# A change to a kernel

A Trainium2 kernel in raw Bass. Each change is traced through the code before it is run; then its result is given, and at the end why.

## The inputs

From the reference program:

~~~python
D_MODEL = 1024
BATCH = 1
SEQ = 1024
DEPTH = 1
DEC_BATCH = 1
DEC_SEQ = 256
PAST_LEN = 128
HEAD_DIM = 64
N_HEADS = 8
N_KV_HEADS = 2
GQ = N_HEADS // N_KV_HEADS
Q_DIM = N_HEADS * HEAD_DIM
KV_DIM = N_KV_HEADS * HEAD_DIM
WINDOW = 128
BLK = 128
N_BUCKETS = 32
MAX_DISTANCE = 128
D_INNER = 1024
SSD_HEAD_DIM = 64
N_SSD_HEADS = D_INNER // SSD_HEAD_DIM
N_SSD_GROUPS = 2
HPG = N_SSD_HEADS // N_SSD_GROUPS
D_STATE = 64
CHUNK = 128
CONV_WIDTH = 5
CONV_PAD = CONV_WIDTH // 2
BC_DIM = N_SSD_GROUPS * D_STATE
CONV_DIM = D_INNER + 2 * BC_DIM
N_EGROUPS = 4
EXPERTS_PER_GROUP = 4
N_EXPERTS = N_EGROUPS * EXPERTS_PER_GROUP
TOP_K_INNER = 2
D_EXPERT = 256
PLE_DIM = 256
EPS = 1e-6
SPLIT_SIZES = [Q_DIM, KV_DIM, KV_DIM, D_INNER, CONV_DIM, N_SSD_HEADS, N_SSD_HEADS, D_MODEL, D_MODEL]
IN_COLS = int(sum(SPLIT_SIZES))
SPLITS = [int(s) for s in np.cumsum(SPLIT_SIZES)[:-1]]
kernel_name = "hybrid_swa_ssd_hmoe_encoder"
~~~

The reference program's inputs, by name, type and shape:

~~~text
x_prompt: float32 [1, 1024, 1024]
x_sample: float32 [1, 256, 1024]
p_prompt: float32 [1, 1, 1024, 256]
p_sample: float32 [1, 1, 256, 256]
g_mix: float32 [1, 1024]
w_in: float32 [1, 1024, 5152]
rel_bias: float32 [32, 8]
attn_sink: float32 [1, 8]
w_attn_out: float32 [1, 512, 1024]
conv_w: float32 [1, 5, 1280]
conv_b: float32 [1, 1280]
a_log_f: float32 [1, 16]
a_log_b: float32 [1, 16]
dt_bias_f: float32 [1, 16]
dt_bias_b: float32 [1, 16]
d_skip: float32 [1, 16]
ssd_norm_g: float32 [1, 1024]
w_ssd_out: float32 [1, 1024, 1024]
w_out: float32 [1, 1024, 1024]
g_ffn: float32 [1, 1024]
router_g: float32 [1, 1024, 4]
router_g_b: float32 [1, 4]
router_e: float32 [1, 1024, 16]
router_e_b: float32 [1, 16]
w_gate_up: float32 [1, 16, 1024, 512]
w_down: float32 [1, 16, 256, 1024]
g_ple: float32 [1, 1024]
w_ple_gate: float32 [1, 1024, 1024]
w_ple_proj: float32 [1, 256, 1024]
g_final: float32 [1024]
~~~

## The kernel

This version passes the check below. Parts that the changes do not touch are left out, as marked.

~~~python
from contextlib import ExitStack
import numpy as np
import concourse.bass as bass
from concourse import mybir
F32 = mybir.dt.float32
F32R = mybir.dt.float32r
I32 = mybir.dt.int32
U32 = mybir.dt.uint32
ALU = mybir.AluOpType
ACT = mybir.ActivationFunctionType
AX = mybir.AxisListType
ds = bass.ds
P = 128
D = 1024
SEQS = (1024, 256)
T = sum(SEQS)
NT = T // P
KT = D // P
# ... lines 19 to 27 left out
N_SSD = 16
SSD_HEAD = 64
HPG = 8
# ... lines 31 to 42 left out
U_Z = U_REST + 22
U_AO = U_Z + 8
U_SO = U_AO + 4
# ... lines 46 to 82 left out
        self.used = []
        self.const = self.at("const", [P, N_CONST], F32, O_CONST)
    def at(self, name, shape, dtype, offset):
        return self.nc.alloc_sbuf_tensor_at(name, shape, dtype, offset=offset)
    def sems(self, ctx, *names):
        made = [self.nc.alloc_semaphore(n) for n in names]
        self.used.extend(made)
        return made
# ... lines 91 to 94 left out
        self.used = []
O_CONST = 16512
O_KEEP = O_CONST + 3872
O_W = O_KEEP + 4256
O_SSD = O_W + 9 * 4096
O_R1 = O_W + 12 * 4096
O_R2 = O_R1 + 20 * 4096
O_ST = O_R2 + 11 * 4096
O_X = O_ST + 20000
def weight_ring(k, tag):
    raw = k.at(f"wraw_{tag}", [P, 2, 1024], F32, O_W)
    hi = k.at(f"whi_{tag}", [P, 2, 1024], F32R, O_W + 2 * 4096)
    lo = k.at(f"wlo_{tag}", [P, 2, 1024], F32R, O_W + 4 * 4096)
    return raw, hi, lo
def split_pair(k, tag, ktiles=KT, offset=O_R1):
    hi = k.at(f"hi_{tag}", [P, ktiles, T], F32R, offset)
    lo = k.at(f"lo_{tag}", [P, ktiles, T], F32R, offset + ktiles * T * 4)
# ... lines 112 to 114 left out
def warm_up(pe, k, bank, count):
    ident = k.const[:, C_ID:C_ID + P]
    for _ in range(count):
        pe.matmul(bank.rearrange("p (a n) -> p a n", a=4), ident, ident.unsqueeze(1).to_broadcast([P, 4, P]),
                  start=True, stop=True)
class ResidentUnits:
    def __init__(self, k, tag, base, more, n_units=8, offset=O_W):
        self.k, self.base, self.n = k, base, n_units
        at = [offset + 4096 * j for j in range(12)] + list(more)
        self.raw = [k.at(f"{tag}_raw{n}", [P, 1024], F32, at[2 * n]) for n in range(n_units)]
        self.lo = [k.at(f"{tag}_lo{n}", [P, 1024], F32R, at[2 * n]) for n in range(n_units)]
        self.hi = [k.at(f"{tag}_hi{n}", [P, 1024], F32R, at[2 * n + 1]) for n in range(n_units)]
        self.w_in = k.sems(None, *(f"{tag}_w_in{n}" for n in range(n_units)))
        self.w_hi, self.w_lo_even, self.w_lo_odd = k.sems(None, f"{tag}_w_hi", f"{tag}_w_lo_even", f"{tag}_w_lo_odd")
# ... lines 129 to 144 left out
        block = ctx.enter_context(nc.Block())
        @block.sync
        def _(sp):
            sp.dma_start(k.const[:, :], d["consts"]).then_inc(loaded, 16)
            sp.wait_ge(loaded, 16)
class TileNorm:
    def __init__(self, k, tag, gain, o_gain, o_stats):
        self.gain = gain
# ... lines 153 to 155 left out
        self.g_in, self.half_set, self.squared, self.scaled, self.rstd, self.normed = k.sems(
            None, *(f"{tag}_{n}" for n in ("g_in", "half_set", "squared", "scaled", "rstd", "normed")))
# ... lines 158 to 176 left out
def pe_channel_tile(pe, out, whi, wlo, hi, lo, ktiles):
    cols = [(0, 512), (512, 512), (1024, 256)]
    for kk in range(ktiles):
        for w, h in ((whi, hi), (whi, lo), (wlo, hi)):
            for n, (c, size) in enumerate(cols):
                mm = pe.matmul(out[:, n, 0:size], w[:, kk, :], h[:, kk, c:c + size],
                               start=(kk == 0 and w is whi and h is hi), stop=(kk == ktiles - 1 and w is wlo))
    return mm
# ... lines 185 to 187 left out
        raw, whi, wlo = ring
# ... lines 189 to 194 left out
        gp = [ctx.enter_context(nc.psum_tensor(f"xbc_p{s}", [P, 3, 512], F32)) for s in range(2)]
        tb = [ctx.enter_context(nc.psum_tensor(f"xbc_t{s}", [P, 4, P], F32)) for s in range(2)]
        w_in = k.sems(ctx, "xbc_w_in0", "xbc_w_in1")
        w_hi, w_lo, mm_done, padded, conv_step, conv_read, silu_done, turned, tok_copied = k.sems(
            ctx, "xbc_w_hi", "xbc_w_lo", "xbc_mm", "xbc_padded", "xbc_conv_step", "xbc_conv_read", "xbc_silu",
            "xbc_turned", "xbc_tok")
        cw_in, pads = k.sems(ctx, "cw_in", "xbc_pads")
        stored = k.sems(ctx, "xbc_stored0", "xbc_stored1")
# ... lines 203 to 207 left out
        block = ctx.enter_context(nc.Block())
# ... lines 209 to 218 left out
            def store(c, s):
                sp.wait_ge(tok_copied, 3 * c + 6)
                sp.dma_start(xtok[:, :, ds(c * P, P)], xt[:, s, :, :]).then_inc(stored[s], 16)
# ... lines 222 to 243 left out
            def split(c, s, n):
                act.wait_ge(w_in[s], 16 * n)
                act.wait_ge(mm_done, c + 1)
                act.activation(whi[:, s, :], raw[:, s, :], ACT.Copy).then_inc(w_hi, 1)
# ... lines 248 to 279 left out
        def _(pool):
            pool.memset(xpad[:, :, :], 0.0).then_inc(pads, 1)
            pool.sem_inc(w_lo, 2)
            with pool.Fori(0, (12 + EARLY) // 2) as i:
                for s in range(2):
                    pool.wait_ge(w_hi, 2 * i + s + 1)
                    pool.tensor_tensor(wlo[:, s, :], raw[:, s, :], whi[:, s, :].bitcast(F32), ALU.subtract).then_inc(w_lo, 1)
# ... lines 287 to 369 left out
        self.rows = k.at("dec_rows", [P, 2, T], F32, offset)
# ... lines 371 to 451 left out
        for bank, at, mask, rhs in ((0, 0, C_GT, f), (0, 160, C_LT, b), (1, 0, C_ONE, q.dta[:, :, :])):
# ... lines 453 to 485 left out
        self.part = k.at("sst_part", [P, 512], F32, o_w + 8704)
        self.run = [k.at(f"sst_run{s}", [P, D], F32, o_run + 4096 * s) for s in range(2)]
        self.x_in = [k.sems(None, f"sst_x_in{n}0", f"sst_x_in{n}1") for n in range(2)]
        self.run_stored = k.sems(None, "sst_stored0", "sst_stored1")
        self.free, self.scaled, self.mm, self.step, self.carried = k.sems(
            None, *(f"sst_{n}" for n in ("free", "scaled", "mm", "step", "carried")))
# ... lines 492 to 535 left out
    def store(self, act, s):
        act.wait_ge(self.carried, 2 * s + 2)
        for n in range(2):
            to, rows = self.chunk(n, s) + (1 if n == 0 else -1), slice(n * 64, (n + 1) * 64)
            act.dma_start(self.k.d["states"][to, rows, :], self.run[s % 2][rows, :]).then_inc(self.run_stored[s % 2], 16)
# ... lines 541 to 590 left out
def stage_project_rest(k, hi, lo, q, ring):
    nc, d = k.nc, k.d
    n_tiles = 22 - EARLY
    with ExitStack() as ctx:
        raw, whi, wlo = ring
        got = k.at("rest_out", [P, 2, T], F32, O_ST)
        spare = [ctx.enter_context(nc.psum_tensor(f"rest_spare{n}", [P, 512], F32)) for n in range(2)]
        decays = Decays(k, q, spare, O_ST + 10240)
        tables = BiasTables(k, spare, decays.rows_read, O_ST + 20736, O_W + 6 * 4096)
        states = States(k, q, spare, O_ST + 10240)
        FIRST = 9
        gp = [ctx.enter_context(nc.psum_tensor(f"rest_p{s}", [P, 3, 512], F32)) for s in range(2)]
        w_in = k.sems(ctx, "rest_w_in0", "rest_w_in1")
        stored = k.sems(ctx, "rest_stored0", "rest_stored1")
        w_hi, w_lo, mm_done, copied = k.sems(ctx, "rest_w_hi", "rest_w_lo", "rest_mm", "rest_copied")
        block = ctx.enter_context(nc.Block())
# ... lines 607 to 614 left out
            def store(c, s):
                sp.wait_ge(copied, c + 3)
                sp.dma_start(d["rest"][ds((c + EARLY) * P, P), :], got[:, s, :]).then_inc(stored[s], 16)
# ... lines 618 to 640 left out
            def split(c, s, n):
                act.wait_ge(w_in[s], 16 * n)
                act.wait_ge(mm_done, c + 1)
                act.activation(whi[:, s, :], raw[:, s, :], ACT.Copy).then_inc(w_hi, 1)
# ... lines 645 to 669 left out
        def _(pool):
            pool.sem_inc(w_lo, 4)
            def rest(c, s):
                pool.wait_ge(w_hi, c + 1)
                pool.tensor_tensor(wlo[:, s, :], raw[:, s, :], whi[:, s, :].bitcast(F32), ALU.subtract).then_inc(w_lo, 1)
            rest(2, 0)
            rest(3, 1)
            tables.pool_line(pool)
            with pool.Fori(2, n_tiles // 2) as i:
                for s in range(2):
                    rest(2 * i + s, s)
        @block.vector
        def _(dve):
            tables.vector_ones(dve)
            decays.vector(dve)
            tables.vector(dve, states.free)
            states.scale(dve, 0)
            for s in range(states.STEPS):
                states.carry(dve, s)
                if s + 1 < states.STEPS:
                    states.scale(dve, s + 1)
# ... lines 691 to 716 left out
def pe_token_tile(pe, out, hi, lo, t, w, c, ktiles=KT):
# ... lines 718 to 723 left out
        mm = pe.matmul(out, lo[:, kk, :], w.hi[n][:, half], start=False, stop=(kk == ktiles - 1))
    return mm
def stage_norm_project_z(k, hi, lo):
# ... lines 727 to 729 left out
    with ExitStack() as ctx:
# ... lines 731 to 744 left out
        stored = k.sems(ctx, *(f"z_stored{s}" for s in range(4)))
        x_in = k.sems(ctx, "z_x_in0", "z_x_in1")
# ... lines 747 to 750 left out
        block = ctx.enter_context(nc.Block())
        @block.sync
        def _(sp):
# ... lines 754 to 757 left out
            def store(n):
                g, c = TILES[n]
                t0, m = GROUPS[g]
                sp.wait_ge(silued, n + 1)
                sp.dma_start(d["zch"][t0:t0 + m, :, c * P:(c + 1) * P].rearrange("t p i -> p t i"),
                             zt[:, n % 4, 0:m * P].rearrange("p (t i) -> p t i", t=m)).then_inc(stored[n % 4], 16)
# ... lines 764 to 777 left out
        def _(act):
# ... lines 779 to 785 left out
            def split(t):
                act.wait_ge(turned, t + 1)
                act.activation(of_tile(hi, t), tp, ACT.Copy).then_inc(hi_s, 1)
# ... lines 789 to 869 left out
        def _(dve):
# ... lines 871 to 877 left out
            def rest(t):
# ... lines 879 to 897 left out
def stage_attention(k, att_hi, att_lo, ring):
    nc, d = k.nc, k.d
    UNITS = 2 * NT
    with ExitStack() as ctx:
# ... lines 902 to 931 left out
        next_raw, next_hi, next_lo = ring
        next_in, next_split = k.sems(ctx, "att_next_in", "att_next_split")
        block = ctx.enter_context(nc.Block())
# ... lines 935 to 951 left out
        def _(pool):
            pool.memset(ks[:, :, :], 0.0).then_inc(v_zero, 1)
            pool.memset(vn[:, :, :, :], 0.0).then_inc(v_zero, 1)
            pool.wait_ge(v_zero, 2)
            pool.memset(vn[:, :, :, HEAD:HEAD + 1], 1.0).then_inc(ones_set, 1)
            for s in range(2):
                pool.wait_ge(next_in, 32)
                pool.tensor_copy(next_hi[:, s, :], next_raw[:, s, :]).then_inc(next_split, 1)
                pool.wait_ge(next_split, s + 1)
                pool.tensor_tensor(next_lo[:, s, :], next_raw[:, s, :], next_hi[:, s, :].bitcast(F32), ALU.subtract)
# ... lines 962 to 1019 left out
        def _(act):
# ... lines 1021 to 1034 left out
            def split(n):
                act.wait_ge(att_turned, n + 1)
                act.activation(att_hi[:, :, n * P:(n + 1) * P], ap_[:, :, :], ACT.Copy).then_inc(att_hi_s, 1)
# ... lines 1038 to 1048 left out
        def _(dve):
# ... lines 1050 to 1081 left out
            def rest(n):
                dve.wait_ge(att_hi_s, n + 1)
                dve.tensor_tensor(att_lo[:, :, n * P:(n + 1) * P], ap_[:, :, :], att_hi[:, :, n * P:(n + 1) * P].bitcast(F32),
                                  ALU.subtract).then_inc(att_lo_s, 1)
            stats(0)
            dve.wait_ge(ones_set, 1)
# ... lines 1088 to 1093 left out
            for u in range(2, UNITS):
                scale(u - 2)
                stats(u)
                if u % 2 and u >= 5:
                    rest((u - 5) // 2)
            scale(UNITS - 2)
# ... lines 1100 to 1224 stand in the diff
    if True:
        raw, whi, wlo = ring
        gate = [k.at(f"so_gate{s}", [P, T], F32, O_ST + s * 5120) for s in range(2)]
        other = [k.at(f"so_other{s}", [P, T], F32, O_ST + 2 * 5120 + s * 5120) for s in range(2)]
        prod = [k.at(f"so_prod{s}", [P, T], F32, O_W + 6 * 4096 + s * 5120) for s in range(2)]
        gp = [ctx.enter_context(nc.psum_tensor(f"so_p{s}", [P, 3, 512], F32)) for s in range(2)]
        w_in = k.sems(ctx, f"so_w_in0", f"so_w_in1")
        g_in = k.sems(ctx, f"so_g_in0", f"so_g_in1")
        w_hi, w_lo, mm_done, sig, used, prod_done = k.sems(
            ctx, *(f"so_{n}" for n in ("w_hi", "w_lo", "mm", "sig", "used", "prod")))
        @block.sync
        def _(sp):
            def load_gate(c):
                if c < 2:
                    sp.wait_ge(y_lo_done, 2 * NT)
                else:
                    sp.wait_ge(used, c - 1)
                sp.dma_start(gate[c % 2][:, :], d["rest"][(14 + c) * P:(15 + c) * P, :]).then_inc(g_in[c % 2], 16)
                sp.dma_start(other[c % 2][:, :], d["mix_a"][c * P:(c + 1) * P, :]).then_inc(g_in[c % 2], 16)
            load_gate(0)
            load_gate(1)
            for u in range(2, KT):
                sp.wait_ge(mm_done, u - 1)
                sp.wait_ge(w_lo, max(u - 3, 0))
                sp.dma_start(raw[:, u % 2, :], d["units"][U_SO + u]).then_inc(w_in[u % 2], 16)
                load_gate(u)
        @block.scalar
        def _(act):
            act.preload_act_table(ACT.Sigmoid)
            for c in range(KT):
                act.wait_ge(g_in[c % 2], 32 * (c // 2 + 1))
                act.activation(gate[c % 2][:, :], gate[c % 2][:, :], ACT.Sigmoid).then_inc(sig, 1)
                if c + 2 < KT:
                    u = c + 2
                    act.wait_ge(w_in[u % 2], 16 * (u // 2))
                    act.wait_ge(mm_done, u - 1)
                    act.activation(whi[:, u % 2, :], raw[:, u % 2, :], ACT.Copy).then_inc(w_hi, 1)
        @block.gpsimd
        def _(pool):
            for u in range(2, KT):
                pool.wait_ge(w_hi, u - 1)
                pool.tensor_tensor(wlo[:, u % 2, :], raw[:, u % 2, :], whi[:, u % 2, :].bitcast(F32), ALU.subtract).then_inc(w_lo, 1)
        @block.tensor
        def _(pe):
            pe.wait_ge(next_split, 4)
            for u in range(KT):
                w, wl = (x[:, u % 2, :].rearrange("p (k c) -> p k c", k=KT) for x in (whi, wlo))
                if u >= 2:
                    pe.wait_ge(w_lo, u - 1)
                    pe.wait_ge(used, u - 1)
                    pe_channel_tile(pe, gp[u % 2], w, wl, hi, lo, KT).then_inc(mm_done, 1)
                    continue
                for n, (c, size, units) in enumerate(TOKENS):
                    if u == 0:
                        pe.wait_ge(y_lo_done, units)
# ... lines 1280 to 1283 left out
                mm.then_inc(mm_done, 1)
        @block.vector
        def _(dve):
            for c in range(KT):
                s = c % 2
                dve.wait_ge(sig, c + 1)
                dve.wait_ge(mm_done, c + 1)
                if c >= 2:
                    dve.wait_ge(used, c - 1)
                dve.tensor_tensor(prod[s][:, 0:1024].rearrange("p (a n) -> p a n", a=2), gp[s][:, 0:2, :],
                                  gate[s][:, 0:1024].rearrange("p (a n) -> p a n", a=2), ALU.mult).then_inc(prod_done, 1)
# ... lines 1295 to 1301 stand in the diff
        o_far = [O_R2]
        def tile(name, shape, dtype=F32):
            x = k.at("scan_" + name, shape, dtype, o_far[0])
# ... lines 1305 to 1336 stand in the diff
                 "c_ready", "m_used", "y_done", "gated", "squared", "ms_done", "logged", "rstd", "normed", "hi_done", "lo_done")
        (par_in, shut_set, ones_set, di_set, eps_set, seg_done, exped, cb_done, cb_ready, m_ready, c_ready, m_used, y_done, gated,
         squared, ms_done, logged, rstd, normed, hi_done, lo_done) = k.sems(ctx, *(f"scan_{n}" for n in names))
        ident = k.const[:, C_ID:C_ID + P]
        def ways(t):
            return [n for n in range(2) if not (n == 0 and t in (0, QB)) and not (n == 1 and t in (QB - 1, NT - 1))]
        def part(t):
            n = ways(t)
            return slice(64 * n[0], 64 * n[-1] + 64)
        def e_loads(t):
# ... lines 1347 to 1390 stand in the diff
                pool.memset(ar[s][:, :, :], 1.0).then_inc(ones_set, 1)
                pool.memset(br[s][:, :, :], 1.0).then_inc(ones_set, 1)
            pool.memset(eps[:, :], EPS).then_inc(eps_set, 1)
            pool.wait_ge(par_in, 32)
            pool.tensor_tensor(di[:, :, :], ident.unsqueeze(1).to_broadcast([P, N_SSD, P]), per_head(dsk[:, :], P), ALU.mult
                               ).then_inc(di_set, 1)
            pool.wait_ge(next_in, 32)
            for n in range(2):
                pool.tensor_copy(next_hi[:, n, :], next_raw[:, n, :]).then_inc(next_split, 1)
                pool.wait_ge(next_split, 2 * n + 1)
                pool.tensor_tensor(next_lo[:, n, :], next_raw[:, n, :], next_hi[:, n, :].bitcast(F32), ALU.subtract
                                   ).then_inc(next_split, 1)
        @block.tensor
        def _(pe):
            def sums(w):
# ... lines 1406 to 1408 left out
                if g == 0:
                    pe.wait_ge(row_in[s], 128 * (t // 2 + 1))
# ... lines 1411 to 1414 left out
                for c in range(4):
                    for r in range(4):
                        rows = slice(32 * r, 32 * r + 2)
# ... lines 1418 to 1420 left out
            def cb(w):
                t, g, s = w // 2, w % 2, w // 2 % 2
                if g == 0:
                    pe.wait_ge(bc_in[s], 64 * (t // 2 + 1))
                if w:
                    pe.wait_ge(cb_ready, w)
                pe.matmul(cm[:, 0:P], bt[s][:, g, :], cc[s][0:64, g, :], start=True, stop=True).then_inc(cb_done, 1)
            def apply(w):
# ... lines 1429 to 1433 left out
                if w >= 2:
                    pe.wait_ge(gated, w - 1)
# ... lines 1436 to 1442 left out
                pe.wait_ge(c_ready, w + 1)
# ... lines 1444 to 1448 left out
                for c in range(4):
# ... lines 1450 to 1454 left out
                    mm.then_inc(m_used, 1)
            def mean(w):
                pe.wait_ge(squared, w + 1)
                if w:
                    pe.wait_ge(logged, w)
                for c in range(4):
# ... lines 1461 to 1469 stand in the diff
                    cb(w + 1)
                apply(w)
                if w:
                    mean(w - 1)
            mean(UNITS - 1)
        @block.scalar
        def _(act):
            act.preload_act_table_set("natural_log_exp_and_others")
            act.activation(idr[:, :], ident, ACT.Copy)
            act.activation(shut[:, :, :], k.const[:, C_GT:C_GT + 2 * P].rearrange("p (a n) -> p a n", a=2), ACT.Copy, scale=NEG
                           ).then_inc(shut_set, 1)
            def exp(w, c):
                act.wait_ge(seg_done, w + 1)
                if w >= 2:
                    act.wait_ge(m_used, 4 * (w - 2) + c + 1)
                act.activation(mx[(4 * w + c) % 8][:, :, :], seg[:, :, c * P:(c + 1) * P], ACT.Exp).then_inc(exped, 1)
            def square(w):
                act.wait_ge(gated, w + 1)
# ... lines 1488 to 1499 left out
            def split(w):
                t, g = w // 2, w % 2
                act.wait_ge(normed, w + 1)
                act.activation(y_hi[:, 4 * g:4 * g + 4, t * P:(t + 1) * P], v[:, :, :], ACT.Copy).then_inc(hi_done, 1)
# ... lines 1504 to 1525 left out
        def _(dve):
            def carried_c(w):
# ... lines 1528 to 1533 left out
                dve.tensor_tensor(cs[g][part(t), :, :], es[g][part(t), :, :],
                                  cc[s][part(t), g, :].unsqueeze(1).to_broadcast([64 * len(ways(t)), HPG, P]), ALU.mult
                                  ).then_inc(c_ready, 1)
            def weigh(w, c):
# ... lines 1538 to 1541 left out
                dve.tensor_tensor(m, m, cb_s[w % 2][:, :].unsqueeze(1).to_broadcast([P, 4, P]), ALU.mult).then_inc(m_ready, 1)
            def gate(w):
                t, g, s = w // 2, w % 2, w // 2 % 2
                dve.wait_ge(m_used, 4 * w + 4)
                dve.wait_ge(z_in[s], 16 * (t // 2 + 1))
# ... lines 1547 to 1549 left out
                dve.tensor_tensor(u[w % 2][:, :, :], yt[w % 2][:, :, :], zs[s][:, 4 * g:4 * g + 4, :], ALU.mult).then_inc(gated, 1)
            def norm(w):
# ... lines 1552 to 1555 left out
                for c in range(4):
                    ins = dve.scalar_tensor_tensor(out=v[:, c, :], in0=u[w % 2][:, c, :],
                                                   scalar=gain[:, 4 * g + c:4 * g + c + 1], in1=rs[w % 2][:, :],
                                                   op0=ALU.mult, op1=ALU.mult)
                ins.then_inc(normed, 1)
# ... lines 1561 to 1566 stand in the diff
            dve.wait_ge(par_in, 32)
            for c in range(4):
                weigh(0, c)
            carried_c(0)
            for w in range(UNITS + 3):
                if 1 <= w <= UNITS:
                    gate(w - 1)
                if w >= 3:
                    rest(w - 3)
                if w + 1 < UNITS:
# ... lines 1577 to 1593 left out
        self.ring = k.at("block_ring", [P, NBLK], I32, O_KEEP + 160)
# ... lines 1595 to 1599 left out
        self.raw = [k.at(f"ex_raw{s}", [P, 6, 1024], F32, O_W + 6 * 4096 * s) for s in range(2)]
        self.lo = k.at("ex_wlo", [P, 2, 6, 1024], F32R, O_W)
        self.hi = k.at("ex_whi", [P, 2, 6, 1024], F32R, O_W + 12 * 4096)
        self.w_in = [k.sems(None, *(f"ex_w_in{s}{n}" for n in range(6))) for s in range(2)]
        self.w_hi = k.sems(None, *(f"ex_w_hi{n}" for n in range(6)))
        self.w_lo = k.sems(None, *(f"ex_w_lo{n}" for n in range(6)))
        self.w_used = k.sems(None, *(f"ex_w_used{n}" for n in range(6)))
        self.x = [k.at(f"ex_x{s}", [P, D], F32, o) for s, o in enumerate((O_X, O_X + 4096, O_W + 24 * 4096, O_W + 25 * 4096))]
        self.x_in = k.sems(None, *(f"ex_x_in{s}" for s in range(4)))
# ... lines 1609 to 1613 left out
        at = (e * 6 + n) * P
# ... lines 1615 to 1629 left out
def stage_out_route(k, mixed, hi, lo, x1, r):
    nc, d = k.nc, k.d
    with ExitStack() as ctx:
# ... lines 1633 to 1637 left out
        part = k.at("nr_part", [P, 2, P], F32, O_ST + 6 * 4096 + 1408)
# ... lines 1639 to 1644 left out
        x_in = k.sems(ctx, "out_x_in0", "out_x_in1")
        tile_done, added, m_hi, m_lo, par_in, stored, turned, copied, routed = k.sems(
# ... lines 1647 to 1650 left out
        block = ctx.enter_context(nc.Block())
# ... lines 1652 to 1671 left out
        def _(pool):
            pool.memset(rw[:, :, :], 0.0).then_inc(rw_zero, 1)
            for n in range(1, 8, 2):
                w.split_lo(pool, n)
            norm.ready(pool)
            for t in range(NT):
                norm.root(pool, t)
# ... lines 1679 to 1768 left out
        at = [O_R2 + NT * 4096]
        def tile(name, shape, dtype=F32):
            x = k.at("rt_" + name, shape, dtype, at[0])
            at[0] += -(-4 * int(np.prod(shape[1:])) // 32) * 32
            return x
# ... lines 1774 to 1811 left out
        block = ctx.enter_context(nc.Block())
# ... lines 1813 to 1980 left out
        def _(pool):
            pool.iota(lane[:, :], [[1, P]], base=0, channel_multiplier=0, allow_small_or_imprecise_dtypes=True
                      ).then_inc(lanes, 1)
            pool.wait_ge(token_set, 1)
            for b in range(2):
                ew.gather(pool, b)
def stage_experts(k, r, ew):
    nc, d = k.nc, k.d
    with ExitStack() as ctx:
        raw, whi, wlo = ew.raw, ew.hi, ew.lo
        o = O_W + 24 * 4096
        xg, x_in = ew.x, ew.x_in
        xh = [k.at(f"ex_xh{s}", [P, KT, P], F32R, o + 4096 * (2 + s)) for s in range(2)]
        xl = [k.at(f"ex_xl{s}", [P, KT, P], F32R, o + 4096 * (4 + s)) for s in range(2)]
        xs = [k.at(f"ex_xs{s}", [P, KT, P], F32, o + 4096 * (6 + s)) for s in range(2)]
# ... lines 1996 to 2008 left out
        w_lo, w_used = ew.w_lo, ew.w_used
        stored = k.sems(ctx, "ex_stored0", "ex_stored1")
# ... lines 2011 to 2014 left out
        block = ctx.enter_context(nc.Block())
# ... lines 2016 to 2023 left out
        def _(sp):
            for e in range(2, N_EXP):
                past = sp.value_load(r.past[0:1, e - 2:e - 1], min_val=2, max_val=NBLK + 2)
                for n in range(6):
                    sp.wait_ge(w_used[n], past)
                    ew.load(sp, e, n)
        @block.vector
        def _(dve):
            for e in range(1, N_EXP):
                ew.split_hi(dve, e, 0)
                for n in range(6):
                    if n < 5:
                        ew.split_hi(dve, e, n + 1)
                    ew.split_lo(dve, e, n)
# ... lines 2038 to 2065 left out
        def _(pe):
# ... lines 2067 to 2077 left out
            def gate_up(b, s):
                need, ring = ring_of(b)
# ... lines 2080 to 2090 left out
            def down(b, s):
                need, ring = ring_of(b)
# ... lines 2093 to 2129 left out
        def _(act):
# ... lines 2131 to 2143 left out
            def gate(b, s):
# ... lines 2145 to 2155 left out
            def store(b, s):
                act.wait_ge(y_copied, b + 2)
                act.dma_start(d["y_slots"][ds(b * P, P), :], ys[s][:, :]).then_inc(stored[s], 16)
# ... lines 2159 to 2173 left out
def stage_output(k, r, x):
    nc, d = k.nc, k.d
    with ExitStack() as ctx:
        halves = [k.at(f"g_{n}", [P, NT, KT, P], F32R, O_R1 + h * NT * 4096) for h, n in enumerate(("hi", "lo"))]
        first, second = (k.at(f"g_{n}", [P, NT, D], F32, O_R1 + h * NT * 4096) for h, n in enumerate(("first", "second")))
        hi, lo = halves
# ... lines 2180 to 2187 left out
        combined, part, turned, hi_s, lo_s = k.sems(ctx, *(f"cm_{n}" for n in ("combined", "part", "turned", "hi", "lo")))
        tile_done, sig, gated, added, stored = k.sems(ctx, "pg_tile", "pg_sig", "pg_gated", "pg_added", "pg_stored")
        ident = k.const[:, C_ID:C_ID + P]
        block = ctx.enter_context(nc.Block())
        @block.sync
        def _(sp):
            def store(t):
                out = d["y_prompt"][0, t * P:(t + 1) * P, :] if t < QB else d["y_sample"][0, (t - QB) * P:(t - QB + 1) * P, :]
                sp.wait_ge(final.normed, t + 1)
                sp.dma_start(out, first[:, t, :]).then_inc(stored, 16)
# ... lines 2198 to 2239 left out
        def _(act):
# ... lines 2241 to 2246 left out
            def split(t):
                act.wait_ge(turned, t + 1)
                act.activation(hi[:, t, :, :], tp[t % 2][:, :, :], ACT.Copy).then_inc(hi_s, 1)
# ... lines 2250 to 2286 left out
        def _(dve):
# ... lines 2288 to 2295 left out
            def rest(t):
# ... lines 2297 to 2328 left out
def build(nc, dram, upto=99):
# ... lines 2330 to 2339 left out
    k.dt_raw = k.at("dt_raw", [P, NT, 32], F32, O_KEEP + 256)
    k.bias = k.at("bias", [P, 3, N_HEADS, BAND], F32, O_R2)
    stage_load_constants(k)
    hi, lo = split_pair(k, "h")
    stage_norm_project_z(k, hi, lo)
    ring = weight_ring(k, "in")
    stage_project_conv(k, hi, lo, ring)
    q = SsdTiles(k)
# ... lines 2348 to 2363 stand in the diff
    r = Routing(k)
    stage_out_route(k, mixed, m_hi, m_lo, x1, r)
    ew = ExpertWeights(k, r)
    stage_route(k, r, ew)
    stage_experts(k, r, ew)
    k.clear_semaphores()
    stage_output(k, r, x1)
def _units(w_in, w_attn_out, w_ssd_out, w_out, w_ple_gate, w_ple_proj):
# ... lines 2372 to 2379 left out
    ao = by_channel(w_attn_out).reshape(4, 2, P, 512).transpose(0, 2, 1, 3).reshape(4, P, 1024)
    units = [by_channel(xbc), by_channel(q), by_channel(kk), by_channel(v), by_channel(ga), by_channel(gs),
             by_token(z), ao, by_channel(w_ssd_out), by_token(w_out), by_token(w_ple_gate), by_token(w_ple_proj)]
    return np.ascontiguousarray(np.concatenate(units)), dt.reshape(KT, P, 32).transpose(1, 0, 2)
def kernel(**inputs):
# ... lines 2385 to 2388 left out
    units, w_dt = _units(a["w_in"][0], a["w_attn_out"][0], a["w_ssd_out"][0], a["w_out"][0], a["w_ple_gate"][0],
# ... lines 2390 to 2414 left out
~~~

## The check

Each version is built for the chip and then run in the instruction-level simulator with its race detector on. The run must end, and the outputs must be finite and agree with the reference within bounds. A version can fail by a data race, a semaphore race, a deadlock, NaN or inf, wrong values, a read of memory that it has not written, or a refusal by the build. The simulator fills memory that was never written with NaN and refuses most reads of bytes that still belong to an earlier tile.

## Change 1, to the kernel above

~~~diff
--- before.py
+++ after.py
@@ -1100,125 +1100,73 @@
             rest(NT - 2)
             scale(UNITS - 1)
             rest(NT - 1)
-def stage_gated(k, tag, hi, lo, ktiles, unit0, gate0, add, out_sbuf=None, ring=None):
+def stage_out_att(k, ctx, block, hi, lo, ring, early):
     nc, d = k.nc, k.d
-    per_unit = KT // ktiles
-    n_units = KT // per_unit
-    with ExitStack() as ctx:
-        raw, whi, wlo = ring or weight_ring(k, tag)
-        gate = [k.at(f"{tag}_gate{s}", [P, T], F32, O_ST + s * 5120) for s in range(2)]
-        other = [k.at(f"{tag}_other{s}", [P, T], F32, O_ST + 2 * 5120 + s * 5120) for s in range(2)] if add else None
-        prod = [k.at(f"{tag}_prod{s}", [P, T], F32, O_W + 6 * 4096 + s * 5120) for s in range(2)]
-        gp = [ctx.enter_context(nc.psum_tensor(f"{tag}_p{s}", [P, 3, 512], F32)) for s in range(2)]
-        w_in = k.sems(ctx, f"{tag}_w_in0", f"{tag}_w_in1")
-        g_in = k.sems(ctx, f"{tag}_g_in0", f"{tag}_g_in1")
-        stored = k.sems(ctx, f"{tag}_stored0", f"{tag}_stored1")
-        w_hi, w_lo, mm_done, sig, used, prod_done = k.sems(
-            ctx, *(f"{tag}_{n}" for n in ("w_hi", "w_lo", "mm", "sig", "used", "prod")))
-        loads = 2 if add else 1
-        block = ctx.enter_context(nc.Block())
-        @block.sync
-        def _(sp):
-            if not add:
-                sp.sem_inc(stored[0], 16)
-                sp.sem_inc(stored[1], 16)
-            def load_unit(u, s):
-                sp.wait_ge(w_lo, u + 1)
-                sp.dma_start(raw[:, s, :], d["units"][ds(unit0 + u, 1), :, :].rearrange("u p n -> (u p) n")
-                             ).then_inc(w_in[s], 16)
-            def load_gate(c, s):
-                sp.wait_ge(used, c + 1)
-                sp.dma_start(gate[s][:, :], d["rest"][ds((gate0 + c) * P, P), :]).then_inc(g_in[s], 16)
-                if add:
-                    sp.dma_start(other[s][:, :], d["mix_a"][ds(c * P, P), :]).then_inc(g_in[s], 16)
-            def store(c, s):
-                sp.wait_ge(used, c + 3)
-                sp.dma_start(d["mix_a"][ds(c * P, P), :], prod[s][:, :]).then_inc(stored[s], 16)
-            if ring:
-                for s in range(2):
-                    sp.sem_inc(w_in[s], 16)
-            else:
-                load_unit(0, 0)
-                load_unit(1, 1)
-            load_gate(0, 0)
-            load_gate(1, 1)
-            with sp.Fori(0, n_units // 2 - 1) as i:
-                for s in range(2):
-                    load_unit(2 * i + s + 2, s)
-                    for c in range(per_unit):
-                        if not add:
-                            store((2 * i + s) * per_unit + c, (s * per_unit + c) % 2)
-                        load_gate((2 * i + s) * per_unit + c + 2, (s * per_unit + c) % 2)
-            for c in range(KT - 2 * per_unit, KT):
-                if not add:
-                    store(c, c % 2)
-                if c < KT - 2:
-                    load_gate(c + 2, c % 2)
-            if not add:
-                sp.wait_ge(stored[0], 16 * (KT // 2 + 1))
-                sp.wait_ge(stored[1], 16 * (KT // 2 + 1))
-        @block.scalar
-        def _(act):
-            act.preload_act_table(ACT.Sigmoid)
-            def split(u, s, n):
-                act.wait_ge(w_in[s], 16 * n)
-                act.wait_ge(mm_done, per_unit * (u + 1))
-                act.activation(whi[:, s, :], raw[:, s, :], ACT.Copy).then_inc(w_hi, 1)
-            def gates(c, s, n):
-                act.wait_ge(g_in[s], 16 * loads * n)
-                act.activation(gate[s][:, :], gate[s][:, :], ACT.Sigmoid).then_inc(sig, 1)
-            if ring:
-                act.sem_inc(w_hi, 2)
-            else:
-                split(0, 0, 1)
-                split(1, 1, 1)
-            with act.Fori(0, n_units // 2 - 1) as i:
-                for s in range(2):
-                    for c in range(per_unit):
-                        gates((2 * i + s) * per_unit + c, (s * per_unit + c) % 2, i * per_unit + (s * per_unit + c) // 2 + 1)
-                    split(2 * i + s + 2, s, i + 2)
-            for c in range(KT - 2 * per_unit, KT):
-                gates(c, c % 2, c // 2 + 1)
-        @block.gpsimd
-        def _(pool):
-            pool.sem_inc(w_lo, 4 if ring else 2)
-            with pool.Fori(1 if ring else 0, n_units // 2) as i:
-                for s in range(2):
-                    pool.wait_ge(w_hi, 2 * i + s + 1)
-                    pool.tensor_tensor(wlo[:, s, :], raw[:, s, :], whi[:, s, :].bitcast(F32), ALU.subtract).then_inc(w_lo, 1)
-        @block.tensor
-        def _(pe):
-            pe.sem_inc(mm_done, 2 * per_unit)
-            if not ring:
-                warm_up(pe, k, gp[0][:, 0, :], 4)
-            with pe.Fori(0, n_units // 2) as i:
-                for s in range(2):
-                    pe.wait_ge(w_lo, 2 * i + s + 3)
-                    for c in range(per_unit):
-                        pe.wait_ge(used, (2 * i + s) * per_unit + c + 1)
-                        w = (x[:, s, c * ktiles * P:(c + 1) * ktiles * P].rearrange("p (k c) -> p k c", k=ktiles)
-                             for x in (whi, wlo))
-                        pe_channel_tile(pe, gp[(s * per_unit + c) % 2], *w, hi, lo, ktiles).then_inc(mm_done, 1)
-        @block.vector
-        def _(dve):
-            dve.sem_inc(used, 2)
-            with dve.Fori(0, KT // 2) as i:
-                for s in range(2):
-                    c = 2 * i + s
-                    dve.wait_ge(sig, c + 1)
-                    dve.wait_ge(mm_done, c + 2 * per_unit + 1)
-                    if not add:
-                        dve.wait_ge(stored[s], 16 * (i + 1))
-                    dve.tensor_tensor(prod[s][:, 0:1024].rearrange("p (a n) -> p a n", a=2), gp[s][:, 0:2, :],
-                                      gate[s][:, 0:1024].rearrange("p (a n) -> p a n", a=2), ALU.mult).then_inc(prod_done, 1)
-                    mm = dve.tensor_tensor(prod[s][:, 1024:T], gp[s][:, 2, 0:256], gate[s][:, 1024:T], ALU.mult)
-                    if not add:
-                        mm.then_inc(used, 1)
-                    else:
-                        mm.then_inc(prod_done, 1)
-                        dve.wait_ge(prod_done, 2 * c + 2)
-                        dve.tensor_tensor(out_sbuf[:, ds(c, 1), :].rearrange("p a t -> p (a t)"), prod[s][:, :],
-                                          other[s][:, :], ALU.add).then_inc(used, 1)
+    UNITS = KT // 2
+    raw, whi, wlo = ring
+    gate = [k.at(f"ao_gate{s}", [P, T], F32, O_ST + s * 5120) for s in range(2)]
+    prod = [k.at(f"ao_prod{s}", [P, T], F32, O_R1 + 10 * 4096 + s * 5120) for s in range(2)]
+    gp = [ctx.enter_context(nc.psum_tensor(f"ao_p{s}", [P, 3, 512], F32)) for s in range(2)]
+    w_in = k.sems(ctx, "ao_w_in0", "ao_w_in1")
+    g_in = k.sems(ctx, "ao_g_in0", "ao_g_in1")
+    stored = k.sems(ctx, "ao_stored0", "ao_stored1")
+    w_hi, w_lo, mm_done, sig, used = k.sems(ctx, *(f"ao_{n}" for n in ("w_hi", "w_lo", "mm", "sig", "used")))
+    @block.sync
+    def _(sp):
+        def load_gate(c):
+            if c >= 2:
+                sp.wait_ge(used, c - 1)
+            sp.dma_start(gate[c % 2][:, :], d["rest"][(6 + c) * P:(7 + c) * P, :]).then_inc(g_in[c % 2], 16)
+        load_gate(0)
+        load_gate(1)
+        for c in range(KT):
+            if c in (1, 3):
+                u = 2 + c // 2
+                sp.wait_ge(mm_done, c + 1)
+                sp.dma_start(raw[:, u % 2, :], d["units"][U_AO + u]).then_inc(w_in[u % 2], 16)
+            if c == 4:
+                early(sp)
+            sp.wait_ge(used, c + 1)
+            sp.dma_start(d["mix_a"][c * P:(c + 1) * P, :], prod[c % 2][:, :]).then_inc(stored[c % 2], 16)
+            if c + 2 < KT:
+                load_gate(c + 2)
+    @block.scalar
+    def _(act):
+        act.preload_act_table(ACT.Sigmoid)
+        for c in range(KT):
+            act.wait_ge(g_in[c % 2], 16 * (c // 2 + 1))
+            act.activation(gate[c % 2][:, :], gate[c % 2][:, :], ACT.Sigmoid).then_inc(sig, 1)
+            if c in (2, 4):
+                u = c // 2 + 1
+                act.wait_ge(w_in[u % 2], 16)
+                act.activation(whi[:, u % 2, :], raw[:, u % 2, :], ACT.Copy).then_inc(w_hi, 1)
+    @block.gpsimd
+    def _(pool):
+        for u in range(2, UNITS):
+            pool.wait_ge(w_hi, u - 1)
+            pool.tensor_tensor(wlo[:, u % 2, :], raw[:, u % 2, :], whi[:, u % 2, :].bitcast(F32), ALU.subtract).then_inc(w_lo, 1)
+    @block.tensor
+    def _(pe):
+        for c in range(KT):
+            u = c // 2
+            if u >= 2:
+                pe.wait_ge(w_lo, u - 1)
+            if c >= 2:
+                pe.wait_ge(used, c - 1)
+            w = (x[:, u % 2, (c % 2) * 4 * P:(c % 2 + 1) * 4 * P].rearrange("p (k c) -> p k c", k=4) for x in (whi, wlo))
+            pe_channel_tile(pe, gp[c % 2], *w, hi, lo, 4).then_inc(mm_done, 1)
+    @block.vector
+    def _(dve):
+        for c in range(KT):
+            s = c % 2
+            dve.wait_ge(sig, c + 1)
+            dve.wait_ge(mm_done, c + 1)
+            if c >= 2:
+                dve.wait_ge(stored[s], 16 * (c // 2))
+            dve.tensor_tensor(prod[s][:, 0:1024].rearrange("p (a n) -> p a n", a=2), gp[s][:, 0:2, :],
+                              gate[s][:, 0:1024].rearrange("p (a n) -> p a n", a=2), ALU.mult)
+            dve.tensor_tensor(prod[s][:, 1024:T], gp[s][:, 2, 0:256], gate[s][:, 1024:T], ALU.mult).then_inc(used, 1)
+    return mm_done, used, stored
 def stage_out_ssd(k, ctx, block, hi, lo, mixed, ring, y_lo_done, next_split):
     nc, d = k.nc, k.d
     TOKENS = ((0, 512, 8), (512, 512, 16), (1024, 256, 20))
@@ -1295,7 +1243,7 @@
                 dve.tensor_tensor(prod[s][:, 1024:T], gp[s][:, 2, 0:256], gate[s][:, 1024:T], ALU.mult).then_inc(prod_done, 1)
                 dve.wait_ge(prod_done, 2 * c + 2)
                 dve.tensor_tensor(mixed[:, c, :], prod[s][:, :], other[s][:, :], ALU.add).then_inc(used, 1)
-def stage_ssd_scan(k, ctx, block, y_hi, y_lo, ring):
+def stage_ssd_scan(k, ctx, block, y_hi, y_lo, ring, out_att):
     nc, d = k.nc, k.d
     UNITS = 2 * NT
     if True:
@@ -1305,32 +1253,30 @@
             o_far[0] += -(-4 * int(np.prod(shape[1:])) // 32) * 32
             assert o_far[0] <= 229368, o_far[0]
             return x
-        es = [tile(f"e{s}", [P, HPG, P]) for s in range(2)]
         cs = [k.at(f"scan_c{s}", [P, HPG, P], F32, O_W + 24576 + 4096 * s) for s in range(2)]
         mx = [k.at(f"scan_m{s}", [P, 4, P], F32, O_W + 32768 + 2048 * s) for s in range(8)]
+        idr = k.at("scan_idr", [P, P], F32R, O_KEEP + 1792)
+        shut = k.at("scan_shut", [P, 2, P], F32R, O_KEEP + 256)
+        es = [tile(f"e{s}", [P, HPG, P]) for s in range(2)]
         xs = [tile(f"x{s}", [P, D]) for s in range(2)]
         zs = [tile(f"z{s}", [P, KT, P]) for s in range(2)]
         hs = [tile(f"h{s}", [P, D]) for s in range(2)]
         ar = [tile(f"a{s}", [P, KT, P]) for s in range(2)]
-        br = [tile(f"b{s}", [P, KT, P]) for s in range(2)]
+        cc = [tile(f"cc{s}", [P, 2, P]) for s in range(2)]
         bt = [tile(f"b_ch{s}", [64, 2, P]) for s in range(2)]
-        cc = [tile(f"cc{s}", [P, 2, P]) for s in range(2)]
-        cb_s = [tile(f"cb{s}", [P, P]) for s in range(2)]
-        di = tile("di", [P, N_SSD, P])
+        assert o_far[0] <= O_ST
         u = [tile(f"u{s}", [P, 4, P]) for s in range(2)]
         sq = tile("sq", [P, 4, P])
         v = tile("v", [P, 4, P])
+        rs = [tile(f"rs{s}", [P, P]) for s in range(2)]
         lnv = tile("lnv", [P, P])
-        rs = [tile(f"rs{s}", [P, P]) for s in range(2)]
+        o_far[0] = O_ST + 2 * 5120
+        br = [tile(f"b{s}", [P, KT, P]) for s in range(2)]
+        di = tile("di", [P, N_SSD, P])
+        cb_s = [tile(f"cb{s}", [P, P]) for s in range(2)]
         eps = tile("eps", [P, 1])
         gain = tile("gain", [P, KT])
-        idr = k.at("scan_idr", [P, P], F32R, O_KEEP + 1792)
-        shut = k.at("scan_shut", [P, 2, P], F32R, O_KEEP + 256)
         dsk = tile("dsk", [P, N_SSD])
-        seg = ctx.enter_context(nc.psum_tensor("scan_seg", [P, 4, 512], F32))
-        yt = [ctx.enter_context(nc.psum_tensor(f"scan_y{s}", [P, 4, P], F32)) for s in range(2)]
-        cm = ctx.enter_context(nc.psum_tensor("scan_cm", [P, 512], F32))
-        ms = ctx.enter_context(nc.psum_tensor("scan_ms", [P, 512], F32))
         row_in, bc_in, e_in, x_in, z_in = (k.sems(ctx, f"scan_{n}0", f"scan_{n}1") for n in (
             "row_in", "bc_in", "e_in", "x_in", "z_in"))
         names = ("par_in", "shut_set", "ones_set", "di_set", "eps_set", "seg_done", "exped", "cb_done", "cb_ready", "m_ready",
@@ -1347,44 +1293,58 @@
             return 16 * sum(len(ways(c)) for c in range(t + 1))
         next_raw, next_hi, next_lo = ring
         next_in, next_split = k.sems(ctx, "scan_next_in", "scan_next_split")
+        def params(sp):
+            sp.dma_start(gain[:, :], d["norm_g"].rearrange("(c p) -> p c", p=P), allow_slow_non_contiguous=True).then_inc(par_in, 16)
+            sp.dma_start(dsk[:, :], d["d_skip"].partition_broadcast(P)).then_inc(par_in, 16)
+        def load_chunk(sp, t):
+            s = t % 2
+            if t < 2:
+                sp.wait_ge(ones_set, 2 * t + 2)
+            else:
+                sp.wait_ge(seg_done, 2 * t - 2)
+            for r in range(4):
+                sp.dma_start(ar[s][32 * r + 1:32 * r + 2, :, :], d["lrow"][t:t + 1, r % 2, r // 2::2, :]).then_inc(row_in[s], 16)
+                sp.dma_start(br[s][32 * r:32 * r + 1, :, :], d["frow"][t:t + 1, r % 2, r // 2::2, :]).then_inc(row_in[s], 16)
+            if t >= 2:
+                sp.wait_ge(cb_done, 2 * t - 2)
+                sp.wait_ge(c_ready, 2 * t - 2)
+            for g in range(2):
+                rows = slice(g * 64, (g + 1) * 64)
+                sp.dma_start(bt[s][:, g, :], d["bc"][rows, t * P:(t + 1) * P]).then_inc(bc_in[s], 16)
+                sp.dma_start(cc[s][rows, :, :], d["bc"][P:2 * P, t * P:(t + 1) * P].rearrange("(g n) i -> n g i", g=2)
+                             ).then_inc(bc_in[s], 16)
+            for g in range(2):
+                if t:
+                    sp.wait_ge(c_ready, 2 * t + g - 1)
+                for n in ways(t):
+                    sp.dma_start(es[g][n * 64:(n + 1) * 64, :, :],
+                                 d["erow"][t, n, g * HPG:(g + 1) * HPG, :].partition_broadcast(64)).then_inc(e_in[g], 16)
+                if g == 0:
+                    if t >= 2:
+                        sp.wait_ge(m_used, 8 * t - 8)
+                    sp.dma_start(xs[s][:, :], d["xtok"][t * P:(t + 1) * P, 0:D]).then_inc(x_in[s], 16)
+                    sp.dma_start(hs[s][part(t), :], d["states"][t, part(t), :]).then_inc(x_in[s], 16)
+            if t == 2:
+                sp.wait_ge(ao_mm, KT)
+                for n in range(2):
+                    sp.dma_start(next_raw[:, n, :], d["units"][U_SO + n]).then_inc(next_in, 16)
+            if t >= 2:
+                sp.wait_ge(gated, 2 * t - 2)
+            sp.dma_start(zs[s][:, :, :], d["zch"][t].rearrange("p (c i) -> p c i", c=KT)).then_inc(z_in[s], 16)
+        def early(sp):
+            params(sp)
+            load_chunk(sp, 0)
+        ao_mm, ao_used, ao_stored = out_att(early)
+        seg = ctx.enter_context(nc.psum_tensor("scan_seg", [P, 4, 512], F32))
+        yt = [ctx.enter_context(nc.psum_tensor(f"scan_y{s}", [P, 4, P], F32)) for s in range(2)]
+        cm = ctx.enter_context(nc.psum_tensor("scan_cm", [P, 512], F32))
+        ms = ctx.enter_context(nc.psum_tensor("scan_ms", [P, 512], F32))
         @block.sync
         def _(sp):
-            sp.dma_start(gain[:, :], d["norm_g"].rearrange("(c p) -> p c", p=P), allow_slow_non_contiguous=True).then_inc(par_in, 16)
-            sp.dma_start(dsk[:, :], d["d_skip"].partition_broadcast(P)).then_inc(par_in, 16)
-            for t in range(NT):
-                s = t % 2
-                if t < 2:
-                    sp.wait_ge(ones_set, 2 * t + 2)
-                else:
-                    sp.wait_ge(seg_done, 2 * t - 2)
-                for r in range(4):
-                    sp.dma_start(ar[s][32 * r + 1:32 * r + 2, :, :], d["lrow"][t:t + 1, r % 2, r // 2::2, :]).then_inc(row_in[s], 16)
-                    sp.dma_start(br[s][32 * r:32 * r + 1, :, :], d["frow"][t:t + 1, r % 2, r // 2::2, :]).then_inc(row_in[s], 16)
-                if t >= 2:
-                    sp.wait_ge(cb_done, 2 * t - 2)
-                    sp.wait_ge(c_ready, 2 * t - 2)
-                for g in range(2):
-                    rows = slice(g * 64, (g + 1) * 64)
-                    sp.dma_start(bt[s][:, g, :], d["bc"][rows, t * P:(t + 1) * P]).then_inc(bc_in[s], 16)
-                    sp.dma_start(cc[s][rows, :, :], d["bc"][P:2 * P, t * P:(t + 1) * P].rearrange("(g n) i -> n g i", g=2)
-                                 ).then_inc(bc_in[s], 16)
-                for g in range(2):
-                    if t:
-                        sp.wait_ge(c_ready, 2 * t + g - 1)
-                    for n in ways(t):
-                        sp.dma_start(es[g][n * 64:(n + 1) * 64, :, :],
-                                     d["erow"][t, n, g * HPG:(g + 1) * HPG, :].partition_broadcast(64)).then_inc(e_in[g], 16)
-                    if g == 0:
-                        if t >= 2:
-                            sp.wait_ge(m_used, 8 * t - 8)
-                        sp.dma_start(xs[s][:, :], d["xtok"][t * P:(t + 1) * P, 0:D]).then_inc(x_in[s], 16)
-                        sp.dma_start(hs[s][part(t), :], d["states"][t, part(t), :]).then_inc(x_in[s], 16)
-                if t == 1:
-                    for n in range(2):
-                        sp.dma_start(next_raw[:, n, :], d["units"][U_SO + n]).then_inc(next_in, 16)
-                if t >= 2:
-                    sp.wait_ge(gated, 2 * t - 2)
-                sp.dma_start(zs[s][:, :, :], d["zch"][t].rearrange("p (c i) -> p c i", c=KT)).then_inc(z_in[s], 16)
+            for t in range(1, NT):
+                load_chunk(sp, t)
+            for n in range(2):
+                sp.wait_ge(ao_stored[n], 16 * (KT // 2))
         @block.gpsimd
         def _(pool):
             for s in range(2):
@@ -1461,9 +1421,9 @@
                     mm = pe.matmul(ms[:, 0:P], k.const[:, C_ONE:C_ONE + P], sq[:, c, :], start=(c == 0),
                                    stop=(c == 3))
                 mm.then_inc(ms_done, 1)
-            warm_up(pe, k, yt[0].rearrange("p a n -> p (a n)"), 6)
+            cb(0)
+            pe.wait_ge(ao_used, KT)
             sums(0)
-            cb(0)
             for w in range(UNITS):
                 if w + 1 < UNITS:
                     sums(w + 1)
@@ -1561,6 +1521,9 @@
             def rest(w):
                 t, g = w // 2, w % 2
                 dve.wait_ge(hi_done, w + 1)
+                if w == 0:
+                    for n in range(2):
+                        dve.wait_ge(ao_stored[n], 16 * (KT // 2))
                 here = slice(t * P, (t + 1) * P)
                 dve.tensor_tensor(y_lo[:, 4 * g:4 * g + 4, here], v[:, :, :], y_hi[:, 4 * g:4 * g + 4, here].bitcast(F32),
                                   ALU.subtract).then_inc(lo_done, 1)
@@ -2348,16 +2311,18 @@
     stage_project_rest(k, hi, lo, q, ring)
     att_hi, att_lo = split_pair(k, "att", 4)
     stage_attention(k, att_hi, att_lo, ring)
-    stage_gated(k, "ao", att_hi, att_lo, 4, U_AO, 6, add=False, ring=ring)
     k.clear_semaphores()
     y_hi, y_lo = split_pair(k, "y")
     mixed = k.at("mixed", [P, KT, T], F32, O_R2)
-    ring = weight_ring(k, "so")
+    so_ring = weight_ring(k, "so")
     with k.nc.Block() as block:
         with ExitStack() as ctx:
-            done = stage_ssd_scan(k, ctx, block, y_hi, y_lo, ring)
+            def out_att(early):
+                with ExitStack() as inner:
+                    return stage_out_att(k, inner, block, att_hi, att_lo, ring, early)
+            done = stage_ssd_scan(k, ctx, block, y_hi, y_lo, so_ring, out_att)
         with ExitStack() as ctx:
-            stage_out_ssd(k, ctx, block, y_hi, y_lo, mixed, ring, *done)
+            stage_out_ssd(k, ctx, block, y_hi, y_lo, mixed, so_ring, *done)
     k.clear_semaphores()
     m_hi, m_lo = split_pair(k, "m")
     x1 = k.at("x1", [P, NT, D], F32, O_R2)
~~~

### Trace

1. Hunks, in order.
 - `stage_gated` is replaced by `stage_out_att`: unrolled, shared `block`, `prod` moved from O_W+24576 to O_R1+40960, new `ao_` semaphores without presets, two 3-bank PSUM tensors, a callback `early(sp)`.
 - `stage_ssd_scan` takes `out_att`. Its tiles are re-laid: es, xs, zs, hs, ar, cc, bt below O_ST; u, sq, v, rs, lnv at O_ST; br, di, cb_s, eps, gain, dsk from O_ST+10240. PSUM is allocated later.
 - The SP loads become `params`, `load_chunk` and `early`. The `next_raw` load moves from t=1 to t=2 behind `ao_mm`. SP ends with waits on `ao_stored`.
 - PE loses `warm_up`; `cb(0)` moves ahead of a wait on `ao_used`, then `sums(0)`.
 - DVE `rest(0)` waits on `ao_stored`.
 - `build`: no separate gated stage, the clear comes before, `so_ring` is a new name.

2. Addresses. O_KEEP=20384, O_W=24640, O_R1=73792, O_R2=155712, O_ST=200768. From O_R2: es, xs, zs, hs and ar take 8192 each, 40960; cc and bt take 2048 each; the sum 45056 lands exactly on O_ST, so `assert o_far[0] <= O_ST` holds. At O_ST: u 4096, sq 2048, v 2048, rs 1024, lnv 512, ending at +9728, below 10240. From 211008: br 8192, di 8192, cb_s 1024, eps 32, gain 32, dsk 64, ending at 228544. The limit in the assert is 229368. The space fits.

3. Overlaps with live `ao` buffers. `gate` fills O_ST..O_ST+10240, under u, sq, v, rs, lnv only. att_hi and att_lo fill O_R1..+40960, exactly y_hi's bytes. `prod` fills O_R1+40960..+51200, inside y_lo. The ring fills O_W..+24576; cs and mx start at O_W+24576, so they are clear. The early loads touch es, xs, zs, hs, ar, cc, bt, br, gain and dsk, none in `gate`. `k.bias` shares O_R2, but its user, attention, belongs to an earlier block.

4. SP in `ao`, by hand. c=0: used≥1, store 0, gate 2. c=1: `sp.wait_ge(mm_done, c + 1)` is 2, load u=2 into raw[0]; used≥2; store 1; gate 3. c=2: store 2, gate 4. c=3: mm_done≥4, load u=3 into raw[1]; store 3, gate 5. c=4: `early(sp)`. Does early hang? It waits `ones_set`≥2, and Pool reaches its memsets only after both weight remainders. ACT splits u=2 at c=2 (w_in[0]=16) and u=3 at c=4, needing gate 4, issued at SP's c=2, and w_in[1], issued at c=3. All these precede c=4 on SP, so Pool proceeds and no cycle forms.

5. Within early, t=0: `ways(0)` is [1]; no c_ready or m_used wait is taken. Row loads raise row_in[0] by 8×16=128, and bc_in[0] gets 64. `ao_mm` is evaluated only under `if t == 2`, after `out_att` has returned it, so the name is bound in time. Semaphores used by early are made before the call.

6. PE: c=0..3 use u=0,1 from attention's ring; c=4 waits w_lo≥1, c=6 w_lo≥2. Each c≥2 waits used≥c-1, freeing gp[c%2]. Does ACT overwrite whi[0] while PE reads it? ACT waits only w_in, but that load was issued after mm_done≥2, when c=0 and c=1 had finished; u=3 likewise after mm_done≥4. Presets are gone and the counts agree: DVE waits mm_done≥c+1. The TensorE page says matmuls complete in order, so an increment on the tile's last one covers the tile.

7. DVE and stores. At c=2 DVE waits stored[0]≥16, at c=7 stored[1]≥48, before rewriting `prod`. The first product carries no increment; the second raises `used`. The Trainium skill on PSUM calls VectorE a strict FIFO, and its Vector page has the next operation wait for the pipe to empty; the write of columns 0:1024 is thus ended when `used` rises. The two products touch disjoint bytes, so neither reads the other's output. Each stored semaphore has one DMA in flight, because store c+2 follows used≥c+3, itself behind store c's completion. g_in is similarly serialized: gate c+2 is issued after used≥c+1, which followed sig c+1. w_in gets one increment per slot.

8. y_hi over att: ACT `split(0)` waits `normed`, which follows PE's scan matmuls, issued after all ao matmuls and `pe.wait_ge(ao_used, KT)`. Ordered. y_lo over `prod`: DMA reads may still run, but `rest(0)` waits both `ao_stored` at 64, four stores each. Later rests follow on DVE. That closes the worst reuse.

9. u over `gate`: DVE's first u write waits m_used≥4, after PE's ao_used≥8, so all reads of `gate` are done. sq, rs, lnv and v come later through `gated`, `ms_done` and successors. Later, so_gate and so_other cover u..lnv and br, di; `y_lo_done`≥20 puts the load after the last rest, hence after PE's use of br and di.

10. PSUM. gp takes two times three banks, 6; the inner stack releases them on return; seg 4, yt 2, cm 1, ms 1 take all 8. Can `cb(0)` hit a bank that DVE still reads? cm is seventh in allocation order, so a stack-like allocator gives it a bank outside gp's six. The allocator's code is not shown. seg and yt, which reuse gp, are first written after `ao_used`≥8. The Trainium skill's PSUM page makes same bank and quadrant the collision condition; cm avoids it under that order. ACT reads cm only after its own ao work.

11. `cb(0)` waits bc_in[0]≥64, issued at SP's c=4 without needing PE's later tiles. SP then needs used≥5..8, which depend on earlier PE work. `load_chunk(1)` waits c_ready≥1, produced by `carried_c(0)` from chunk 0's data. At t=2 `ao_mm`≥8 is long since met; Pool's `next_in` wait blocks only Pool. No hang.

12. so_ring over the old ring: next_raw loads after ao_mm=8. Tile 7 needed w_lo 2, hence Pool's and ACT's raw reads are over. Pool writes next_hi after next_in=32, after PE's last read. `next_split` still ends at 4, PE's wait in the output stage.

13. DRAM: mix_a is written by ao and read in the output stage by SP, after `sp.wait_ge(ao_stored[n], 64)`. Gate rows start at 6, as `gate0` did. Scan's other sources are written in earlier blocks whose tails are left out.

14. `warm_up` has no waiter. Removed presets leave no wait behind. The operands are legal: Pool touches only SBUF, DVE takes one PSUM input, and each matmul writes one bank.

15. Weighing: no fault followed. The riskiest new access is y_lo over `prod` still being stored, closed by `dve.wait_ge(ao_stored[n], 16 * (KT // 2))`; next is the early cm write, resting on bank order. The forecast is a pass.

Verdict before the run: it passes the check (chance of passing: 86 in 100).

### Result

The version passed the check. It also gave the right result on a Trainium2 chip.

## Why change 1 passed

A near version deadlocked:

~~~text
DeadlockException: Deadlock detected!
simulate(): machine quiescent with 11 timeline(s) still parked — deadlock:
  Core 0: DVE waits for ACT, ACT waits for SP, SP waits for DVE.
  The program has branches, so an instruction said to be still to come may never run.
  Core 0: DVE is stuck at I-6758 (EventSemaphore, just before kernel.py:1166): ao_sig (Sem142) is 6 and must be >= 7. ACT I-6417 (Activation, kernel.py:1138) would add 1, but ACT is stuck at it; 1 more instruction would add to it.
[cut]
~~~

From that version to this one:

~~~diff
--- before.py
+++ after.py
@@ -1334,6 +1334,5 @@
         def early(sp):
             params(sp)
-            for t in range(2):
-                load_chunk(sp, t)
+            load_chunk(sp, 0)
         ao_mm, ao_used, ao_stored = out_att(early)
         seg = ctx.enter_context(nc.psum_tensor("scan_seg", [P, 4, 512], F32))
@@ -1343,5 +1342,5 @@
         @block.sync
         def _(sp):
-            for t in range(2, NT):
+            for t in range(1, NT):
                 load_chunk(sp, t)
             for n in range(2):
~~~

The easiest place to break is SP's order. `early(sp)` runs inside `stage_out_att`'s loop at `c == 4`, before SP has issued gates 6 and 7. Whatever `early` waits for must therefore come without them. Besides `params(sp)`, which waits for nothing, this version calls only `load_chunk(sp, 0)`. That waits `ones_set` ≥ 2; the guard `if t:` skips `c_ready`, and the `t >= 2` waits are skipped too. Pool reaches its memsets after the u=3 remainder. That needs ACT's split at c=4, whose gate and weights SP had already issued.

The near version also ran `load_chunk` for t=1 there. `sp.wait_ge(c_ready, 2 * t + g - 1)` then asks for 1, and `c_ready` comes from DVE's `carried_c(0)`, which follows DVE's whole `ao` loop. SP had issued gates 0 to 5, so `ao_sig` stood at 6. DVE needs 7, ACT needs gate 6, and SP would issue that only after the parked wait. The message prints exactly this: DVE waits for ACT, ACT for SP, SP for DVE. The part printed does not name SP's semaphore; of the waits in that trip, `ones_set` is raised by Pool and only `c_ready` by DVE, so by the code it is `c_ready`.

Chunk 1 now follows the loop, when DVE can reach `carried_c(0)`. The rule comes from the code's in-order waits, and the message confirms it.

The trace in hindsight. Steps 4, 5 and 11 decide it: early needs only `ones_set`, "no c_ready or m_used wait is taken", and chunk 1's `c_ready` wait stands after the loop.

No outright false number appears on recount: 45056, 9728, 228544, 128 and 64 all hold. Step 7 is too wide in "its Vector page has the next operation wait for the pipe to empty": the Trainium skill's Vector page says that an operation not held starts earlier; that the write of columns 0:1024 is ended when `used` rises rests on the strict FIFO order. The passed check and right chip result accept that order here without proving the rule. Step 10 rested on unseen allocator order; the pass found no conflict there. Step 13 rested on left-out tails.

To carry over. When loads are hoisted into another stage's loop on an in-order queue, check every wait in each hoisted trip against what that queue must still issue. A first trip may be guarded where the second already waits on the consumer.
